# Source tidying across the recurrence, output-projection and feed-forward stages: semaphore declarations, a mask-merge helper, a store and a load helper's signature

A Trainium2 kernel in raw Bass, reviewed for correctness before it was run.

## The reference

~~~python
import numpy as np
import jax
import jax.numpy as jnp
from jax import lax
D_MODEL = 1024
BATCH = 1
SEQ = 2048
DEPTH = 1
N_MIXERS = 3
NORM_EPS = 1e-6
NEG_INF = -1e30
RWKV_HEAD_DIM = 64
RWKV_HEADS = D_MODEL // RWKV_HEAD_DIM
DECAY_LORA = 64
ICLR_LORA = 64
VALUE_LORA = 32
GATE_LORA = 128
RWKV_GN_EPS = 64e-5
N_RWKV_LAYERS = len(range(0, DEPTH, N_MIXERS))
N_VRES = N_RWKV_LAYERS - 1
NSA_HEADS = 16
NSA_KV_GROUPS = 2
NSA_HEAD_DIM = D_MODEL // NSA_HEADS
CMP_BLOCK = 32
CMP_STRIDE = 16
CMP_HIDDEN = 256
SLC_BLOCK = 64
SLC_TOPK = 16
WINDOW = 512
Q_BLOCK = 128
FORCE_BONUS = 1e4
NSA_IN_DIM = NSA_HEADS * NSA_HEAD_DIM + 6 * NSA_KV_GROUPS * NSA_HEAD_DIM + 3 * NSA_HEADS
N_NSA_LAYERS = len(range(1, DEPTH, N_MIXERS))
GLA_HEADS = 4
GLA_KEY_DIM = D_MODEL // 2
GLA_VAL_DIM = D_MODEL
GLA_GATE_LORA = 16
GLA_TAU = 16.0
GLA_CHUNK = 64
GLA_NORM_EPS = 1e-5
GLA_IN_DIM = 2 * GLA_KEY_DIM + 2 * GLA_VAL_DIM + GLA_GATE_LORA
N_GLA_LAYERS = len(range(2, DEPTH, N_MIXERS))
D_FF = 2816
FFN_CONV = 3
kernel_name = 'hybrid_rwkv7_nsa_gla_convffn'
def rms_norm(x, g, eps=NORM_EPS):
    x32 = x.astype(jnp.float32)
    y = x32 * lax.rsqrt(jnp.mean(x32 * x32, axis=-1, keepdims=True) + eps)
    return (y * g.astype(jnp.float32)).astype(x.dtype)
def shift_right(x, n):
    return jnp.pad(x, ((0, 0), (n, 0), (0, 0)))[:, :x.shape[1]]
def rwkv7_step(state, inp):
    r, w, k, v, a, b = inp
    sa = jnp.einsum('bhij,bhj->bhi', state, a)
    state = state * w[:, :, None, :] + sa[..., None] * b[:, :, None, :] + v[..., None] * k[:, :, None, :]
    y = jnp.einsum('bhij,bhj->bhi', state, r)
    return state, y
def rwkv7_time_mix(x, mu, w_rkv, w0, w1, w2, a0, a1, a2, g1, g2, k_k, k_a, r_k, ln_w, ln_b, w_o, v_first, vres):
    B, S, D = x.shape
    H, N = RWKV_HEADS, RWKV_HEAD_DIM
    f32 = jnp.float32
    xx = shift_right(x, 1) - x
    xr, xw, xk, xv, xa, xg = (x + xx * mu[c] for c in range(6))
    r = xr @ w_rkv[0]
    k = xk @ w_rkv[1]
    v = xv @ w_rkv[2]
    w = -jax.nn.softplus(-(w0 + jnp.tanh(xw @ w1) @ w2)) - 0.5
    decay = jnp.exp(-jnp.exp(w.astype(f32)))
    a = jax.nn.sigmoid(a0 + (xa @ a1) @ a2)
    g = jax.nn.sigmoid(xg @ g1) @ g2
    if vres is None:
        v_first = v
    else:
        v0, v1, v2 = vres
        v = v + (v_first - v) * jax.nn.sigmoid(v0 + (xv @ v1) @ v2)
    kk = (k * k_k).reshape(B, S, H, N).astype(f32)
    kk = kk / jnp.maximum(jnp.linalg.norm(kk, axis=-1, keepdims=True), 1e-12)
    k = k * (1 + (a - 1) * k_a)
    heads = lambda t: t.reshape(B, S, H, N).astype(f32)
    r_h, k_h, v_h, a_h = heads(r), heads(k), heads(v), heads(a)
    seq_major = lambda t: jnp.swapaxes(t, 0, 1)
    xs = (seq_major(r_h), seq_major(heads(decay)), seq_major(k_h), seq_major(v_h),
          seq_major(-kk), seq_major(kk * a_h))
    _, y = lax.scan(rwkv7_step, jnp.zeros((B, H, N, N), f32), xs)
    y = seq_major(y)
    mean = jnp.mean(y, axis=-1, keepdims=True)
    var = jnp.var(y, axis=-1, keepdims=True)
    y = ((y - mean) * lax.rsqrt(var + RWKV_GN_EPS)).reshape(B, S, D) * ln_w + ln_b
    bonus = jnp.sum(r_h * k_h * r_k, axis=-1, keepdims=True) * v_h
    out = (y + bonus.reshape(B, S, D)).astype(x.dtype) * g
    return out @ w_o, v_first
def cmp_to_slc_overlap(n_cmp, n_slc):
    start = np.arange(n_cmp) * CMP_STRIDE
    end = start + CMP_BLOCK - 1
    s_start = np.arange(n_slc) * SLC_BLOCK
    s_end = s_start + SLC_BLOCK - 1
    return ((end[:, None] >= s_start[None, :]) & (start[:, None] <= s_end[None, :])).astype(np.float32)
def nsa_mix(x, w_in, cmp_w1, cmp_b1, cmp_w2, cmp_pe, w_o):
    B, S, _ = x.shape
    H, G, dh = NSA_HEADS, NSA_KV_GROUPS, NSA_HEAD_DIM
    hpg = H // G
    f32 = jnp.float32
    q, kv, gates = jnp.split(x @ w_in, [H * dh, H * dh + 6 * G * dh], axis=-1)
    q = q.reshape(B, S, G, hpg, dh) * (dh ** -0.5)
    kv = kv.reshape(B, S, 6, G, dh)
    k_cmp, v_cmp, k_slc, v_slc, k_win, v_win = (kv[:, :, c] for c in range(6))
    gates = jax.nn.sigmoid(gates.reshape(B, S, G, hpg, 3))
    n_cmp = (S - CMP_BLOCK) // CMP_STRIDE + 1
    tok = np.arange(n_cmp)[:, None] * CMP_STRIDE + np.arange(CMP_BLOCK)[None, :]
    def compress(t, c):
        blk = t[:, tok] + cmp_pe[c][:, None, :]
        blk = jnp.swapaxes(blk, 2, 3).reshape(B, n_cmp, G, CMP_BLOCK * dh)
        return jax.nn.gelu(blk @ cmp_w1[c] + cmp_b1[c]) @ cmp_w2[c]
    kc, vc = compress(k_cmp, 0), compress(v_cmp, 1)
    cmp_end = jnp.asarray(tok[:, -1], jnp.int32)
    n_slc = S // SLC_BLOCK
    top_n = min(SLC_TOPK, n_slc)
    overlap = jnp.asarray(cmp_to_slc_overlap(n_cmp, n_slc))
    to_blocks = lambda t: jnp.transpose(t.reshape(B, n_slc, SLC_BLOCK, G, dh), (0, 3, 1, 2, 4))
    ks_b, vs_b = to_blocks(k_slc), to_blocks(v_slc)
    gather = jax.vmap(jax.vmap(lambda blocks, ix: blocks[ix]))
    blk_id = jnp.arange(n_slc, dtype=jnp.int32)
    in_blk = jnp.arange(SLC_BLOCK, dtype=jnp.int32)
    pad = ((0, 0), (WINDOW, 0), (0, 0), (0, 0))
    kw, vw = jnp.pad(k_win, pad), jnp.pad(v_win, pad)
    win_off = jnp.arange(WINDOW + Q_BLOCK, dtype=jnp.int32) - WINDOW
    def query_block(qb):
        t0 = qb * Q_BLOCK
        pos_q = t0 + jnp.arange(Q_BLOCK, dtype=jnp.int32)
        qc = lax.dynamic_slice_in_dim(q, t0, Q_BLOCK, axis=1)
        gc = lax.dynamic_slice_in_dim(gates, t0, Q_BLOCK, axis=1)
        vis = cmp_end[None, :] <= pos_q[:, None]
        s = jnp.einsum('bqghd,bngd->bghqn', qc, kc).astype(f32)
        p_cmp = jax.nn.softmax(jnp.where(vis, s, NEG_INF), axis=-1) * jnp.any(vis, axis=-1)[:, None]
        o_cmp = jnp.einsum('bghqn,bngd->bqghd', p_cmp.astype(vc.dtype), vc)
        imp = jnp.einsum('bghqn,nj->bgqj', p_cmp, overlap)
        cur = pos_q // SLC_BLOCK
        causal = blk_id[None, :] * SLC_BLOCK <= pos_q[:, None]
        forced = (blk_id[None, :] == 0) | (blk_id[None, :] == cur[:, None]) | (blk_id[None, :] == cur[:, None] - 1)
        score = jnp.where(causal, imp + FORCE_BONUS * forced, NEG_INF)
        _, idx = lax.top_k(score, top_n)
        kg, vg = gather(ks_b, idx), gather(vs_b, idx)
        tok_pos = idx[..., None] * SLC_BLOCK + in_blk
        s = jnp.einsum('bqghd,bgqnld->bghqnl', qc, kg).astype(f32)
        s = jnp.where(tok_pos[:, :, None] <= pos_q[:, None, None], s, NEG_INF)
        p = jax.nn.softmax(s.reshape(*s.shape[:4], -1), axis=-1)
        o_slc = jnp.einsum('bghqm,bgqmd->bqghd', p.astype(vg.dtype),
                           vg.reshape(B, G, Q_BLOCK, top_n * SLC_BLOCK, dh))
        kwc = lax.dynamic_slice_in_dim(kw, t0, WINDOW + Q_BLOCK, axis=1)
        vwc = lax.dynamic_slice_in_dim(vw, t0, WINDOW + Q_BLOCK, axis=1)
        pos_k = t0 + win_off
        wmask = ((pos_k[None, :] <= pos_q[:, None]) & (pos_k[None, :] > pos_q[:, None] - WINDOW)
                 & (pos_k[None, :] >= 0))
        s = jnp.einsum('bqghd,bkgd->bghqk', qc, kwc).astype(f32)
        p = jax.nn.softmax(jnp.where(wmask, s, NEG_INF), axis=-1)
        o_win = jnp.einsum('bghqk,bkgd->bqghd', p.astype(vwc.dtype), vwc)
        o = gc[..., 0:1] * o_cmp + gc[..., 1:2] * o_slc + gc[..., 2:3] * o_win
        return o.reshape(B, Q_BLOCK, H * dh)
    out = lax.map(query_block, jnp.arange(S // Q_BLOCK, dtype=jnp.int32))
    out = jnp.swapaxes(out, 0, 1).reshape(B, S, H * dh)
    return out @ w_o
def gla_step(state, inp):
    qe_c, kd_c, v_c, dec_c = inp
    o_c = jnp.einsum('bihd,bhdv->bihv', qe_c, state)
    state = dec_c[..., None] * state + jnp.einsum('bjhd,bjhv->bhdv', kd_c, v_c)
    return state, o_c
def gla_mix(x, w_in, a_up, a_bias, norm_w, w_o):
    B, S, D = x.shape
    H = GLA_HEADS
    dk, dv = GLA_KEY_DIM // H, GLA_VAL_DIM // H
    C = GLA_CHUNK
    nc = S // C
    f32 = jnp.float32
    q, k, v, r, a_dn = jnp.split(x @ w_in, [GLA_KEY_DIM, 2 * GLA_KEY_DIM, 2 * GLA_KEY_DIM + GLA_VAL_DIM,
                                            2 * GLA_KEY_DIM + 2 * GLA_VAL_DIM], axis=-1)
    q = (q.reshape(B, nc, C, H, dk) * (dk ** -0.5)).astype(f32)
    k = k.reshape(B, nc, C, H, dk).astype(f32)
    v = v.reshape(B, nc, C, H, dv).astype(f32)
    log_a = jax.nn.log_sigmoid((a_dn @ a_up + a_bias).astype(f32)) / GLA_TAU
    b = jnp.cumsum(log_a.reshape(B, nc, C, H, dk), axis=2)
    b_last = b[:, :, -1:]
    qe = q * jnp.exp(b)
    ke = k * jnp.exp(-b)
    kd = k * jnp.exp(b_last - b)
    A = jnp.einsum('bnihd,bnjhd->bnhij', qe, ke)
    A = jnp.where(jnp.tril(jnp.ones((C, C), bool)), A, 0.0)
    o_intra = jnp.einsum('bnhij,bnjhv->bnihv', A, v)
    decay = jnp.exp(b_last[:, :, 0])
    xs = tuple(jnp.moveaxis(t, 1, 0) for t in (qe, kd, v, decay))
    _, o_inter = lax.scan(gla_step, jnp.zeros((B, H, dk, dv), f32), xs)
    o = (o_intra + jnp.moveaxis(o_inter, 0, 1)).reshape(B, S, H, dv)
    o = o * lax.rsqrt(jnp.mean(o * o, axis=-1, keepdims=True) + GLA_NORM_EPS) * norm_w.astype(f32)
    o = o * jax.nn.silu(r.reshape(B, S, H, dv).astype(f32))
    return o.reshape(B, S, GLA_VAL_DIM).astype(x.dtype) @ w_o
def conv_ffn(x, w_in, conv_w, conv_b, w_out):
    gate, up = jnp.split(x @ w_in, 2, axis=-1)
    gate = sum(conv_w[FFN_CONV - 1 - s] * shift_right(gate, s) for s in range(FFN_CONV)) + conv_b
    return (jax.nn.silu(gate) * up) @ w_out
def setup_inputs(seed: int = 0) -> dict:
    key = jax.random.key(seed)
    ks = iter(jax.random.split(key, 40))
    def nrm(shape, scale):
        return scale * jax.random.normal(next(ks), shape, jnp.float32)
    D, F = D_MODEL, D_FF
    R, V, NN, NG = N_RWKV_LAYERS, N_VRES, N_NSA_LAYERS, N_GLA_LAYERS
    H, N = RWKV_HEADS, RWKV_HEAD_DIM
    dh = NSA_HEAD_DIM
    gla_dv = GLA_VAL_DIM // GLA_HEADS
    return {
        'x': nrm((BATCH, SEQ, D), 1.0),
        'norm_g': 1.0 + nrm((DEPTH, 4, D), 0.02),
        'ffn_w_in': nrm((DEPTH, D, 2 * F), D ** -0.5),
        'ffn_conv_w': nrm((DEPTH, FFN_CONV, F), FFN_CONV ** -0.5),
        'ffn_conv_b': nrm((DEPTH, F), 0.02),
        'ffn_w_out': nrm((DEPTH, F, D), F ** -0.5),
        'rwkv_mu': jax.random.uniform(next(ks), (R, 6, D), jnp.float32),
        'rwkv_w_rkv': nrm((R, 3, D, D), D ** -0.5),
        'rwkv_w0': nrm((R, D), 0.5),
        'rwkv_w1': nrm((R, D, DECAY_LORA), D ** -0.5),
        'rwkv_w2': nrm((R, DECAY_LORA, D), 0.1 * DECAY_LORA ** -0.5),
        'rwkv_a0': nrm((R, D), 0.5),
        'rwkv_a1': nrm((R, D, ICLR_LORA), D ** -0.5),
        'rwkv_a2': nrm((R, ICLR_LORA, D), 0.1 * ICLR_LORA ** -0.5),
        'rwkv_g1': nrm((R, D, GATE_LORA), D ** -0.5),
        'rwkv_g2': nrm((R, GATE_LORA, D), GATE_LORA ** -0.5),
        'rwkv_k_k': 0.85 + nrm((R, D), 0.05),
        'rwkv_k_a': 1.0 + nrm((R, D), 0.05),
        'rwkv_r_k': nrm((R, H, N), 0.1),
        'rwkv_ln_w': 1.0 + nrm((R, D), 0.02),
        'rwkv_ln_b': nrm((R, D), 0.02),
        'rwkv_w_o': nrm((R, D, D), D ** -0.5),
        'rwkv_v0': nrm((V, D), 0.5),
        'rwkv_v1': nrm((V, D, VALUE_LORA), D ** -0.5),
        'rwkv_v2': nrm((V, VALUE_LORA, D), 0.1 * VALUE_LORA ** -0.5),
        'nsa_w_in': nrm((NN, D, NSA_IN_DIM), D ** -0.5),
        'nsa_cmp_w1': nrm((NN, 2, CMP_BLOCK * dh, CMP_HIDDEN), (CMP_BLOCK * dh) ** -0.5),
        'nsa_cmp_b1': nrm((NN, 2, CMP_HIDDEN), 0.02),
        'nsa_cmp_w2': nrm((NN, 2, CMP_HIDDEN, dh), CMP_HIDDEN ** -0.5),
        'nsa_cmp_pe': nrm((NN, 2, CMP_BLOCK, dh), 0.1),
        'nsa_w_o': nrm((NN, NSA_HEADS * dh, D), (NSA_HEADS * dh) ** -0.5),
        'gla_w_in': nrm((NG, D, GLA_IN_DIM), D ** -0.5),
        'gla_a_up': nrm((NG, GLA_GATE_LORA, GLA_KEY_DIM), GLA_GATE_LORA ** -0.5),
        'gla_a_bias': nrm((NG, GLA_KEY_DIM), 0.5),
        'gla_norm_w': 1.0 + nrm((NG, gla_dv), 0.02),
        'gla_w_o': nrm((NG, GLA_VAL_DIM, D), GLA_VAL_DIM ** -0.5),
    }
def reference(x, norm_g, ffn_w_in, ffn_conv_w, ffn_conv_b, ffn_w_out,
              rwkv_mu, rwkv_w_rkv, rwkv_w0, rwkv_w1, rwkv_w2, rwkv_a0, rwkv_a1, rwkv_a2,
              rwkv_g1, rwkv_g2, rwkv_k_k, rwkv_k_a, rwkv_r_k, rwkv_ln_w, rwkv_ln_b, rwkv_w_o,
              rwkv_v0, rwkv_v1, rwkv_v2,
              nsa_w_in, nsa_cmp_w1, nsa_cmp_b1, nsa_cmp_w2, nsa_cmp_pe, nsa_w_o,
              gla_w_in, gla_a_up, gla_a_bias, gla_norm_w, gla_w_o):
    h = x
    v_first = None
    for i in range(DEPTH):
        kind, j = i % N_MIXERS, i // N_MIXERS
        y = rms_norm(h, norm_g[i, 0])
        if kind == 0:
            vres = None if j == 0 else (rwkv_v0[j - 1], rwkv_v1[j - 1], rwkv_v2[j - 1])
            y, v_first = rwkv7_time_mix(y, rwkv_mu[j], rwkv_w_rkv[j], rwkv_w0[j], rwkv_w1[j], rwkv_w2[j],
                                        rwkv_a0[j], rwkv_a1[j], rwkv_a2[j], rwkv_g1[j], rwkv_g2[j],
                                        rwkv_k_k[j], rwkv_k_a[j], rwkv_r_k[j], rwkv_ln_w[j], rwkv_ln_b[j],
                                        rwkv_w_o[j], v_first, vres)
        elif kind == 1:
            y = nsa_mix(y, nsa_w_in[j], nsa_cmp_w1[j], nsa_cmp_b1[j], nsa_cmp_w2[j], nsa_cmp_pe[j], nsa_w_o[j])
        else:
            y = gla_mix(y, gla_w_in[j], gla_a_up[j], gla_a_bias[j], gla_norm_w[j], gla_w_o[j])
        h = h + rms_norm(y, norm_g[i, 1])
        y = conv_ffn(rms_norm(h, norm_g[i, 2]), ffn_w_in[i], ffn_conv_w[i], ffn_conv_b[i], ffn_w_out[i])
        h = h + rms_norm(y, norm_g[i, 3])
    return h
_drawn_inputs = setup_inputs
def setup_inputs(seed=0):
    import zlib
    import numpy as np
    out = dict(_drawn_inputs(seed))
    spreads = {}
    factors = {'ffn_conv_b': 5.01,
     'rwkv_w1': 5.391,
     'rwkv_w2': 5.367,
     'rwkv_k_k': 5.465,
     'rwkv_ln_w': 3.553,
     'rwkv_ln_b': 3.615}
    for name, (base, spread) in spreads.items():
        noise = np.random.default_rng([zlib.crc32(name.encode()), seed]).standard_normal(out[name].shape)
        drawn = base * np.exp(spread * noise) if base else spread * noise
        out[name] = jnp.asarray(drawn.astype(out[name].dtype))
    for name, factor in factors.items():
        out[name] = (out[name] * factor).astype(out[name].dtype)
    return out
~~~

## The kernel before

This version passed the check below.

Parts that the change does not touch are left out, as marked.

~~~python
import concourse.bass as bass
from concourse import mybir
from contextlib import ExitStack
import numpy as np
f32 = mybir.dt.float32
f16 = mybir.dt.float16
bf16 = mybir.dt.bfloat16
u32 = mybir.dt.uint32
f32r = mybir.dt.float32r
ALU = mybir.AluOpType
ACT = mybir.ActivationFunctionType
P = 128
D = 1024
S = 2048
KC = D // P
HD = 64
C = 128
NCH = S // C
LW, LA, LG = 64, 64, 128
F = 2816
FC = F // P
NORM_EPS = 1e-6
GN_EPS = 64e-5
CREDIT = 64
DECAY = float(np.exp(-0.5))
G0, MU, W0, A0, K_K, K_A, R_K, LN_W, LN_B, G2 = 0, 8, 56, 64, 72, 80, 88, 96, 104, 112
NV = 120
SA, SR, SB, SK, SV, SG, SBV, SM, SE = 0, 128, 256, 384, 512, 640, 768, 896, 897
ROW = 898
class Consts:
    pass
def constants(nc, ctx, a):
    k = Consts()
    sb = lambda n, s, d=f32: ctx.enter_context(nc.sbuf_tensor(n, s, d))
# ... lines 35 to 40 left out
    with ExitStack() as c:
        rows = c.enter_context(nc.sbuf_tensor("vec_rows", [P, P], f32))
        pv = c.enter_context(nc.psum_tensor("pv", [P, P], f32))
        sem = lambda n: c.enter_context(nc.semaphore(n))
        rows_loaded, built, transposed, copied = sem("rows_loaded"), sem("built"), sem("transposed"), sem("copied")
        with nc.Block() as block:
            @block.sync
            def _(sp):
# ... lines 49 to 51 left out
                for at, v in lots:
                    sp.dma_start(rows[at:at + KC, :], v.rearrange("(c p) -> c p", p=P)).then_inc(rows_loaded, 16)
                sp.dma_start(rows[R_K:R_K + KC, :],
                             a["rwkv_r_k"][0, :, :].rearrange("(c h) n -> c (h n)", h=2)).then_inc(rows_loaded, 16)
# ... lines 56 to 77 left out
            def _(dve):
                dve.wait_ge(transposed, 1)
                nc.vector.tensor_copy(k.vec[:, :], pv[:, 0:NV]).then_inc(copied, 1)
                dve.wait_ge(copied, 1)
                nc.vector.tensor_scalar(k.w0_half[:, :], k.vec[:, W0:W0 + KC], 0.5, None, ALU.mult).then_inc(copied, 1)
                nc.vector.tensor_scalar(k.a0_half[:, :], k.vec[:, A0:A0 + KC], 0.5, None, ALU.mult).then_inc(copied, 1)
                nc.vector.tensor_scalar(k.one_less_ka[:, :], k.vec[:, K_A:K_A + KC], -1.0, 1.0,
                                        ALU.mult, ALU.add).then_inc(copied, 1)
                dve.wait_ge(copied, 4)
    return k
def project(nc, k, a, scratch):
    T = 256
    NT = S // T
    TB = T // P
    assert TB == T // C
    x_rows = a["x"][0, :, :].rearrange("(n p) d -> n p d", p=P)
    with ExitStack() as c:
        sb = lambda n, s, d=f32: c.enter_context(nc.sbuf_tensor(n, s, d))
        ps = lambda n: c.enter_context(nc.psum_tensor(n, [P, 512], f32))
        sem = lambda n: nc.alloc_semaphore(name=n)
# ... lines 98 to 144 left out
        with nc.Block() as block:
# ... lines 146 to 264 left out
            def _(dve):
                V = nc.vector
# ... lines 267 to 301 left out
                def tile(tt, last):
                    blend(tt, 1, 1)
                    dve.wait_ge(kk_ready, CREDIT + KC * tt)
                    for p in range(KC):
                        dve.wait_ge(ss_ready, CREDIT + KC * tt + p + 1)
                        V.tensor_scalar(rnorm[:, p, :], pS[:, 0:T], 1e-24, None, ALU.max).then_inc(ss_taken, 1)
                    blend(tt, 2, 4)
                    blend(tt, 3, 5)
# ... lines 310 to 383 left out
            def _(pe):
                T_ = nc.tensor
# ... lines 386 to 462 left out
def recur(nc, k, scratch, gated):
    Q = 4
    NBK = 2
    GROUPS = ((0, 1), (2, 3))
    QP = KC // Q
    QH = 2 * QP
    LEVELS = [2, 4, 8, 16, 32, 64]
    MASKED = 4
    NI = NCH
    with ExitStack() as c:
        sb = lambda n, s, d=f32: c.enter_context(nc.sbuf_tensor(n, s, d))
        sem = lambda n: nc.alloc_semaphore(name=n)
# ... lines 475 to 488 left out
        U = [sb(f"U{q}", [P, QP, P]) for q in range(Q)]
# ... lines 490 to 503 left out
        bank = [[c.enter_context(nc.psum_tensor(f"bank{q}_{j}", [P, 512], f32)) for j in range(NBK)] for q in range(Q)]
# ... lines 505 to 512 left out
        NF = len(fills)
# ... lines 514 to 518 left out
        def csem(n):
            credited.append(sem(n))
            return credited[-1]
        ends = {"centred": 1, "var": 2}
# ... lines 523 to 528 left out
        def wait_taken(eng, q, i, name):
            e, n = nth(name, i)
            eng.wait_ge(took[e][q], CREDIT + per[e] * i + n)
        def wait_filled(eng, q, i, name):
            n = ends[name] if type(i) is int and i == NI else place(name) + 1
            eng.wait_ge(filled[q], CREDIT + NF * i + n)
        def wait_bank(eng, q, i, name, *needs):
            n = place(name)
            for e in ("act", "dve"):
                counts = [nth(f)[1] for f in needs if nth(f)[0] == e]
                last, its = fills[n - NBK]
                if its == e:
                    counts.append(nth(last)[1] - (per[e] if n < NBK else 0))
                if counts:
                    eng.wait_ge(took[e][q], CREDIT + per[e] * i + max(counts))
        rows_loaded = [csem(f"rowsB_loaded{u}") for u in range(2)]
        expanded = csem("expanded"); lT_ready = [csem(f"lT_ready{q}") for q in range(Q)]
        tT_ready = [csem(f"tT_ready{q}") for q in range(Q)]; rhs16_ready = [csem(f"rhs16_ready{q}") for q in range(Q)]
        scale_ready = [csem(f"scale_ready{g}") for g in range(2)]; z_scaled = [csem(f"z_scaled{q}") for q in range(Q)]
        masks = sem("masks"); cleared = sem("cleared")
        held = sem("held")
        yn_ready = csem("yn_ready"); ya_ready = csem("ya_ready"); gated_ready = csem("gated_ready"); yg_ready = csem("yg_ready")
        yg_stored = csem("yg_stored")
        flat = lambda t: t[:, :, :, :, :].rearrange("p g a h d -> p (g a h d)")
        set_up = {}
        def wait_set_up(eng):
            eng.wait_ge(masks, set_up["masks"])
            eng.wait_ge(cleared, set_up["cleared"])
        rounds = ["tok0", "tok1", "centred", "bk0", "var", "bk1", "mv", "t"]
        rounds += [f"{kind}{m}" for m in LEVELS for kind in ("u", "w", "wT") if (kind, m) != ("w", LEVELS[-1])]
        rounds += ["z0", "r0", "d0", "r1", "d1", "w1T", "U", "zn", "Y"]
        LAG = 9
        def all_steps(eng, do):
            def step(i, u, first=False):
                for n, name in enumerate(rounds):
                    do(name, i, u, GROUPS[0], 0)
                    if n >= LAG:
                        do(rounds[n - LAG], i, u, GROUPS[1], 1)
                    elif not first:
                        do(rounds[n - LAG], i - 1, 1 - u, GROUPS[1], 1)
            step(0, 0, first=True)
            with eng.Fori(0, NI // 2 - 1) as j:
                step(2 * j + 1, 1)
# ... lines 572 to 582 left out
        with nc.Block() as block:
            @block.gpsimd
            def _(pool):
                G = nc.gpsimd
# ... lines 587 to 591 left out
                for j, op in ((0, ALU.is_gt), (1, ALU.is_ge)):
                    v = causal[:, j * C:(j + 1) * C]
                    G.affine_select(out=v, in_=v, pattern=[[1, C]], compare_op=op, fill=0.0, base=0,
                                    channel_multiplier=-1).then_inc(masks, 1); n += 1
                for table, part, sizes in ((lower, 0, LEVELS[:MASKED]), (upper, 1, [1] + LEVELS[:MASKED])):
                    for j, m in enumerate(sizes):
                        v = table[:, j, :].rearrange("p (b e x) -> p b e x", e=2, x=m)
                        G.memset(v[:, :, 1 - part, :], 0.0).then_inc(masks, 1); n += 1
                        v = v[:, :, part, :]
                        row0 = m * (1 - part)
                        G.affine_select(out=v, in_=v, pattern=[[-2 * m, C // (2 * m)], [0, m]], compare_op=ALU.is_ge,
                                        fill=0.0, base=-row0, channel_multiplier=1).then_inc(masks, 1); n += 1
# ... lines 604 to 614 left out
                def finish(i, slot, qs):
                    for q in qs:
                        pool.wait_ge(yn_ready, CREDIT + Q * i + q + 1)
                        pairs = slice(q * QP, (q + 1) * QP)
                        if q == qs[0]:
                            pool.wait_ge(yg_stored, CREDIT + 16 * Q * i)
                        G.tensor_tensor(yg[q][:, :, :], yc[q][:, :, :], yn[q][:, :, :], ALU.mult).then_inc(ya_ready, 1)
                        pool.wait_ge(ya_ready, CREDIT + Q * i + q + 1)
                        G.tensor_tensor(yg[q][:, :, :], yg[q][:, :, :], rows[slot][:, pairs, SG:SG + C], ALU.mult)\
                         .then_inc(gated_ready, 1)
                        pool.wait_ge(gated_ready, CREDIT + Q * i + q + 1)
                        G.tensor_tensor(yg[q][:, :, :], yg[q][:, :, :], rows[slot][:, pairs, SBV:SBV + C], ALU.add)\
                         .then_inc(yg_ready, 1)
                    pool.wait_ge(yg_ready, CREDIT + Q * i + qs[-1] + 1)
                with pool.Fori(0, NI // 2) as j:
                    for u in range(2):
                        i = 2 * j + u
                        wait_rows(pool, i, u)
                        for qs in GROUPS:
                            wait_filled(pool, qs[-1], i - 1, "k1")
                            pool.sem_inc(held, 1)
                            for q in qs:
                                for p in range(QP):
                                    for h in range(2):
                                        part = slice(h * HD, (h + 1) * HD)
                                        G.tensor_copy(arx[q][part, p, h, :], rows[u][part, q * QP + p, SA:SB])\
                                            .then_inc(expanded, 1)
# ... lines 642 to 656 left out
            def _(sp):
                def store(i):
                    for q in range(Q):
                        sp.wait_ge(yg_ready, CREDIT + Q * i + q + 1)
                        sp.dma_start(gated[bass.ds(i, 1), q * QP:(q + 1) * QP, :, :].rearrange("o p q r -> q (o p) r"),
                                     yg[q][:, :, :]).then_inc(yg_stored, 16)
                def load(i, u):
                    sp.wait_ge(yg_ready, CREDIT + Q * i)
                    sp.dma_start(rows[u][:, :, :], scratch[bass.ds(i, 1), :, :, :].rearrange("o p q r -> q (o p) r"))\
                      .then_inc(rows_loaded[u], 16)
# ... lines 667 to 677 left out
            def _(act):
# ... lines 679 to 683 left out
                def do(name, i, u, qs, g):
                    for q in qs:
# ... lines 686 to 690 left out
                        elif name == "centred":
                            act.wait_ge(ya_ready, CREDIT + Q * (i - 1) + q + 1)
                            wait_filled(act, q, i, "centred")
                            got = bank_of(q, "centred")[:, 0:QP * C].rearrange("p (a t) -> p a t", t=C)
# ... lines 695 to 717 left out
                            copy(q, i, "w1T", w1T[q][:, :, :],
                                 bank_of(q, "w1T")[:, 0:QP * C].rearrange("p (a t) -> p a t", t=C))
                        elif name == "Y":
                            copy(q, i, "Y", y[q][:, :, :],
                                 bank_of(q, "Y")[:, 0:QP * C].rearrange("p (a t) -> p a t", t=C))
                wait_set_up(act)
                all_steps(act, do)
                do("centred", NI, 0, range(Q), 0)
                do("var", NI, 0, range(Q), 0)
            @block.vector
            def _(dve):
                V = nc.vector
                by_head = lambda b: b[:, :].rearrange("p (h t) -> p h t", t=C)
                both_masks = causal[:, :].bitcast(u32).unsqueeze(1).to_broadcast([P, 2, 2 * C])
                def grow(q, m, table, mask, b, part):
                    dve.sem_inc(held, 1)
                    if m < 32:
                        V.copy_predicated(table[:, :, :], mask.bitcast(u32).unsqueeze(1).to_broadcast([P, QH, C]),
                                          by_head(b)).then_inc(took["dve"][q], 1)
                        return
                    for at in range(0, C, 2 * m):
                        down, across = slice(at + m * (1 - part), at + m * (2 - part)), slice(at + m * part, at + m * (1 + part))
                        last = V.tensor_scalar(table[down, :, across], by_head(b)[down, :, across], 1.0, None, ALU.mult)
                    last.then_inc(took["dve"][q], 1)
                def do(name, i, u, qs, g):
                    if name == "w1T":
                        pairs = slice(qs[0] * QP, (qs[-1] + 1) * QP)
                        wait_rows(dve, i, u)
                        dve.wait_ge(scale_ready[g], CREDIT + 2 * i)
                        V.tensor_tensor(scale[g][:, :, :], scale[g][:, :, :], rows[u][:, pairs, SM:SM + 1], ALU.mult)\
                         .then_inc(scale_ready[g], 1)
                        dve.wait_ge(scale_ready[g], CREDIT + 2 * i + 1)
                        for n, q in enumerate(qs):
                            wait_taken(dve, q, i - 1, "zn")
                            wait_filled(dve, q, i, "d1")
                            for p in range(QP):
                                V.scalar_tensor_tensor(
                                    out=z[q][:, p, :], in0=zt[q][:, p, :], scalar=scale[g][:, n * QP + p, :],
                                    in1=k.ones_head[:, :], op0=ALU.mult, op1=ALU.mult).then_inc(z_scaled[q], 1)
                        for q in qs:
                            dve.wait_ge(z_scaled[q], CREDIT + QP * (i + 1))
                        V.tensor_copy(scale[g][:, :, :], rows[u][:, pairs, SE:SE + 1]).then_inc(scale_ready[g], 1)
                        return
                    for q in qs:
# ... lines 762 to 771 left out
                        elif name == "u2":
                            wait_taken(dve, q, i, "var")
                            V.reciprocal(yn[q][:, :, :], yn[q][:, :, :]).then_inc(yn_ready, 1)
                        elif name[0] == "w":
                            m = int(name.lstrip("wT"))
# ... lines 777 to 824 left out
            def _(pe):
                T = nc.tensor
# ... lines 827 to 832 left out
                def do(name, i, u, qs, g):
                    if name == "tok0":
                        wait_rows(pe, i, u)
                    for q in qs:
# ... lines 837 to 927 left out
                        elif name == "Y":
                            wait_bank(pe, q, i, "Y")
                            b = bank_of(q, "Y")
                            for p in range(QP):
                                cols = slice(p * C, (p + 1) * C)
                                T.matmul(b[:, cols], z[q][:, p, :], rows[u][:, q * QP + p, SR:SR + C],
                                         start=True, stop=False, skip_group_check=True)
                                for of, att, last in (("U", att_b, False), ("V", att_k, True)):
                                    for h in range(2):
                                        part = slice(h * HD, (h + 1) * HD)
                                        left = U[q][:, p, part] if of == "U" else tok[q][:, p, 2, part]
                                        mm = T.matmul(b[part, cols], left, att[q][:, p, h, C:2 * C],
                                                      start=False, stop=last, skip_group_check=True)
                            mm.then_inc(filled[q], 1)
# ... lines 942 to 945 left out
def attend_out(nc, k, a, gated, h_dram, y2_dram):
    NB = S // P
    HALVES = D // 512
    HI, LO = 0, 1
    PASSES = ((HI, HI), (HI, LO), (LO, HI))
    x_rows = a["x"][0, :, :].rearrange("(n p) d -> n p d", p=P)
    w_dram = a["rwkv_w_o"][0, :, :].rearrange("(c p) f -> p c f", p=P)
    with ExitStack() as c:
        sb = lambda n, s, d=f32: c.enter_context(nc.sbuf_tensor(n, s, d))
        ps = lambda n: c.enter_context(nc.psum_tensor(n, [P, 512], f32))
        sem = lambda n: nc.alloc_semaphore(name=n)
# ... lines 957 to 964 left out
        rs = [sb(f"rs{s}", [P, 1]) for s in range(2)]
        ss2 = [sb(f"ss2_{s}", [P, 1]) for s in range(2)]
        rs2 = [sb(f"rs2_{s}", [P, 1]) for s in range(2)]
        h = [sb(f"h{s}", [P, D]) for s in range(2)]
        hn = [sb(f"hn{s}", [P, D]) for s in range(2)]
        y2_raw = sb("y2_raw", [P, KC, P])
        y2 = [sb(f"y2_{s}", [P, 2, KC, P], f32r) for s in range(2)]
        eps = sb("eps_c", [P, 1])
        pO = [[ps(f"pO{s}_{j}") for j in range(HALVES)] for s in range(2)]
        pT = [[ps(f"pT{s}_{j}") for j in range(2)] for s in range(2)]
        credited = []
        def csem(n):
            credited.append(sem(n))
            return credited[-1]
        g_loaded = [csem(f"g_loaded{s}") for s in range(2)]; xr_loaded = [csem(f"xr_loaded{s}") for s in range(2)]
        g_hi = csem("g_hi"); g_lo = csem("g_lo")
        o_made = csem("o_ready"); squared = csem("squared"); mean1 = csem("mean1"); root1 = csem("root1")
        rs_ready = csem("rs_ready"); scaled = csem("scaled"); h_ready = csem("h_ready"); squared2 = csem("squared2")
        root2 = csem("root2"); rs2_ready = csem("rs2_ready"); hn_ready = csem("hn_ready")
        t_made = csem("t_ready"); y2_made = csem("y2_made"); y2_hi = csem("y2_hi"); y2_lo = csem("y2_lo")
        h_stored = [csem(f"h_stored{s}") for s in range(2)]; y2_stored = [csem(f"y2_stored{s}") for s in range(2)]
        w_loaded = [sem(f"wo_loaded{q}") for q in range(KC)]; w_hi = sem("wo_hi"); w_lo = sem("wo_lo"); eps_set = sem("eps_set")
        post_loaded = sem("post_g_loaded")
        with nc.Block() as block:
            @block.gpsimd
            def _(pool):
                for s in credited:
                    pool.sem_inc(s, CREDIT)
        def steps(eng, step):
            step(0, 0, first=True)
            with eng.Fori(0, NB // 2 - 1) as j:
                step(2 * j + 1, 1)
                step(2 * j + 2, 0)
            step(NB - 1, 1, last=True)
        with nc.Block() as block:
            @block.sync
            def _(sp):
                def load_g(n, s):
                    sp.dma_start(g_raw[s][:, :, :], gated[bass.ds(n + 1, 1), :, :, :].rearrange("o p q r -> q (o p) r"))\
                      .then_inc(g_loaded[s], 16)
                def load_x(n, s):
                    sp.dma_start(xr[s][:, :], x_rows[bass.ds(n, 1), :, :].rearrange("o p d -> p (o d)"))\
                      .then_inc(xr_loaded[s], 16)
                def step(n, s, first=False, load=True):
# ... lines 1009 to 1011 left out
                    if not first:
                        sp.wait_ge(y2_lo, CREDIT + n)
                        sp.dma_start(y2_dram[:, :, :, bass.ds((n - 1) * P, P)], y2[1 - s][:, :, :, :].bitcast(f32))\
                          .then_inc(y2_stored[1 - s], 16)
                    sp.wait_ge(h_ready, CREDIT + 2 * (n + 1))
                    sp.dma_start(h_dram[bass.ds(n, 1), :, :].rearrange("o p d -> p (o d)"), h[s][:, :])\
                      .then_inc(h_stored[s], 16)
                    if load:
                        load_x(n + 2, s)
                load_g(0, 0)
                for q in range(KC):
                    sp.dma_start(w_raw[:, q, :], w_dram[:, q, :]).then_inc(w_loaded[q], 16)
                load_x(0, 0)
                sp.dma_start(post_g[:, :], a["norm_g"][0, 1:2, :].to_broadcast([P, D])).then_inc(post_loaded, 16)
                load_g(1, 1)
                load_x(1, 1)
                step(0, 0, first=True)
                with sp.Fori(0, NB // 2 - 2) as j:
                    step(2 * j + 1, 1)
                    step(2 * j + 2, 0)
                step(NB - 3, 1)
                step(NB - 2, 0, load=False)
                step(NB - 1, 1, load=False)
                sp.wait_ge(y2_lo, CREDIT + NB)
                sp.dma_start(y2_dram[:, :, :, (NB - 1) * P:NB * P], y2[1][:, :, :, :].bitcast(f32)).then_inc(y2_stored[1], 16)
                for s in range(2):
                    sp.wait_ge(h_stored[s], CREDIT + 16 * (NB // 2))
                    sp.wait_ge(y2_stored[s], CREDIT + 16 * (NB // 2))
            @block.gpsimd
            def _(pool):
                nc.gpsimd.memset(eps[:, :], NORM_EPS).then_inc(eps_set, 1)
                with pool.Fori(0, NB // 2) as j:
                    for s in range(2):
                        pool.wait_ge(y2_hi, CREDIT + 2 * j + s + 1)
                        nc.gpsimd.tensor_tensor(y2[s][:, LO, :, :], y2_raw[:, :, :], y2[s][:, HI, :, :].bitcast(f32),
                                                ALU.subtract).then_inc(y2_lo, 1)
            @block.tensor
            def _(pe):
                def transposes(n, s):
                    pe.wait_ge(hn_ready, CREDIT + n + 1)
                    pe.wait_ge(y2_made, CREDIT + 2 * (n - 1))
                    for i in range(2):
                        for q in range(4):
                            mm = nc.tensor.transpose(pT[s][i][:, q * P:(q + 1) * P],
                                                     hn[s][:, (4 * i + q) * P:(4 * i + q + 1) * P], k.ident[:, :])
                        mm.then_inc(t_made, 1)
                def step(n, s, first=False, last=False):
                    pe.wait_ge(g_lo, CREDIT + n + 1)
                    pe.wait_ge(scaled, CREDIT + 2 * (n - 1))
                    if first:
                        for q in range(KC):
                            pe.wait_ge(w_lo, q + 1)
                            for half in range(HALVES):
                                for j, (x, y) in enumerate(PASSES):
# ... lines 1066 to 1079 left out
                steps(pe, step)
                transposes(NB - 1, 1)
            @block.scalar
            def _(act):
# ... lines 1084 to 1087 left out
                def high_y2(n, s):
                    act.wait_ge(y2_made, CREDIT + 2 * (n + 1))
                    act.wait_ge(y2_stored[s], CREDIT + 8 * (n - s))
                    nc.scalar.activation(y2[s][:, HI, :, :], y2_raw[:, :, :], ACT.Copy).then_inc(y2_hi, 1)
                def step(n, s, first=False, last=False):
                    if not last:
# ... lines 1094 to 1111 left out
                    if not first:
                        high_y2(n - 1, 1 - s)
                act.wait_ge(eps_set, 1)
                high(0, 0)
                for q in range(KC):
                    act.wait_ge(w_loaded[q], 16)
                    nc.scalar.activation(w[:, HI, q, :], w_raw[:, q, :], ACT.Copy).then_inc(w_hi, 1)
                steps(act, step)
                high_y2(NB - 1, 1)
            @block.vector
            def _(dve):
                V = nc.vector
# ... lines 1124 to 1134 left out
                def step(n, s, first=False, last=False):
# ... lines 1136 to 1143 left out
                    for half in range(HALVES):
                        cols = slice(half * 512, (half + 1) * 512)
                        V.scalar_tensor_tensor(out=h[s][:, cols], in0=pO[s][half][:, :], scalar=rs[s][:, :],
                                               in1=post_g[:, cols], op0=ALU.mult, op1=ALU.mult).then_inc(scaled, 1)
                    dve.wait_ge(xr_loaded[s], CREDIT + 8 * (n + 2 - s))
                    for half in range(HALVES):
                        cols = slice(half * 512, (half + 1) * 512)
                        dve.wait_ge(scaled, CREDIT + 2 * n + half + 1)
                        V.tensor_tensor(h[s][:, cols], h[s][:, cols], xr[s][:, cols], ALU.add).then_inc(h_ready, 1)
# ... lines 1153 to 1157 left out
                    dve.wait_ge(t_made, CREDIT + 2 * (n - 1))
                    V.tensor_scalar(hn[s][:, :], h[s][:, :], rs2[s][:, :], None, ALU.mult).then_inc(hn_ready, 1)
                low(0, 0)
                for q in range(KC):
                    dve.wait_ge(w_hi, q + 1)
                    V.tensor_tensor(w[:, LO, q, :], w_raw[:, q, :], w[:, HI, q, :].bitcast(f32), ALU.subtract)\
                     .then_inc(w_lo, 1)
                dve.wait_ge(post_loaded, 16)
                steps(dve, step)
                take_y2(NB - 1, 1)
def ffn(nc, k, a, h_dram, y2_dram, out):
    T = 512
    NT = S // T
    TB = T // P
    HALVES = D // 512
    ITEMS = 2 * FC
    HI, LO = 0, 1
    PASSES = ((HI, HI), (HI, LO), (LO, HI))
# ... lines 1176 to 1178 left out
    with ExitStack() as c:
        sb = lambda n, s, d=f32: c.enter_context(nc.sbuf_tensor(n, s, d))
        sem = lambda n: nc.alloc_semaphore(name=n)
        post_g = sb("post_g3", [P, D])
        y2 = sb("y2_split", [P, 2, KC, T], f32r)
        w_raw = [sb(f"w_raw{s}", [P, 2, KC * P]) for s in range(2)]
        w = [sb(f"w_split{s}", [P, 2, 2, KC * P], f32r) for s in range(2)]
        acts = sb("acts", [P, FC, T])
        act = [sb(f"act_split{s}", [P, 2, T], f32r) for s in range(2)]
        halo = sb("halo", [P, FC, 2])
        gate = [sb(f"gate{s}", [P, T + 2]) for s in range(2)]
        conv = [sb(f"conv{s}", [P, T]) for s in range(2)]
        conv_rows = sb("conv_rows", [4 * FC, P])
        conv_vec = sb("conv_vec", [P, 4, FC])
        o_sb = sb("o_sb", [P, TB, D])
        hb = sb("hb", [P, TB, D])
        squares = [sb(f"squares_f{s}", [P, 512]) for s in range(2)]
        ss = sb("ss_f", [P, TB, HALVES]); ss_sum = sb("ss_sum", [P, TB]); rs = sb("rs_f", [P, TB]); eps = sb("eps_f", [P, 1])
        po = [[c.enter_context(nc.psum_tensor(f"po{b}_{h}", [P, 512], f32)) for h in range(HALVES)] for b in range(TB)]
        pg, pu = [po[s][0] for s in range(2)], [po[s][1] for s in range(2)]
        credited = []
        def csem(n):
            credited.append(sem(n))
            return credited[-1]
        w_out_loaded = [csem(f"w_out_loaded{s}") for s in range(2)]; w_in_loaded = [csem(f"w_in_loaded{s}") for s in range(2)]
        y2_loaded = sem("y2_loaded"); hb_loaded = sem("hb_loaded"); stored = sem("out_stored")
        hi_made = csem("w_hi_made"); lo_made = csem("w_lo_made"); item_done = csem("item_done")
        act_hi_made = csem("act_hi_made"); act_lo_made = csem("act_lo_made")
        gate_made = csem("gate_made"); gate_copied = csem("gate_copied"); halo_in = csem("halo_in")
        halo_out = csem("halo_out"); conv0 = csem("conv0"); conv1 = csem("conv1"); conv2 = csem("conv2")
        silu_ready = csem("silu_ready"); act_ready = csem("act_ready")
        o_made = csem("o_made"); squared = csem("squared_f"); taken = csem("taken_f"); summed = csem("summed_f")
        root = csem("root_f"); rs_ready = csem("rs_ready_f"); scaled = csem("scaled_f"); out_ready = csem("out_ready")
        conv_loaded = sem("conv_loaded"); conv_t = sem("conv_t"); set_up = sem("set_up_f"); post_loaded = sem("post_loaded")
        held = sem("held_f")
        with nc.Block() as block:
            @block.gpsimd
            def _(pool):
                for s in credited:
                    pool.sem_inc(s, CREDIT)
        with nc.Block() as block:
            @block.sync
            def _(sp):
                def load_in(m, f, s, slot_sem=None):
                    sp.wait_ge(lo_made, CREDIT + m - 1)
                    sp.dma_start(w_raw[s][:, 0, :].rearrange("p (c f) -> p c f", f=P), w_in[:, :, bass.ts(f, P)])\
                      .then_inc(w_in_loaded[s], 16)
                    sp.dma_start(w_raw[s][:, 1, :].rearrange("p (c f) -> p c f", f=P), w_in[:, :, bass.ds(f * P + F, P)])\
                      .then_inc(w_in_loaded[s], 16)
                sp.dma_start(conv_rows[0:3 * FC, :], a["ffn_conv_w"][0, :, :].rearrange("w (c p) -> (w c) p", p=P))\
                  .then_inc(conv_loaded, 16)
                sp.dma_start(conv_rows[3 * FC:4 * FC, :], a["ffn_conv_b"][0, :].rearrange("(c p) -> c p", p=P))\
                  .then_inc(conv_loaded, 16)
                with sp.Fori(0, NT) as tt:
                    m0 = ITEMS * tt
                    with sp.Fori(0, FC // 2) as g:
                        for s in range(2):
                            load_in(m0 + 2 * g + s, 2 * g + s, s)
                    with sp.Fori(0, FC // 2) as g:
                        for s in range(2):
                            f = 2 * g + s
                            sp.wait_ge(lo_made, CREDIT + m0 + FC + f - 1)
                            sp.dma_start(w_raw[s][:, 0, :], w_out[bass.ds(f, 1), :, :].rearrange("o p d -> p (o d)"))\
                              .then_inc(w_out_loaded[s], 16)
                load_in(ITEMS * NT, 0, 0)
            @block.gpsimd
            def _(pool):
                nc.gpsimd.memset(eps[:, :], NORM_EPS).then_inc(set_up, 1)
                nc.gpsimd.memset(halo[:, :, :], 0.0).then_inc(set_up, 1)
                for q in range(KC):
                    pool.dma_start(y2[:, :, q, :].bitcast(f32), y2_dram[:, :, q, 0:T]).then_inc(y2_loaded, 16)
                pool.dma_start(post_g[:, :], a["norm_g"][0, 3:4, :].to_broadcast([P, D])).then_inc(post_loaded, 16)
                def tile(tt, last):
                    if not last:
                        for q in range(KC):
                            pool.wait_ge(item_done, CREDIT + ITEMS * tt + FC + 2 * q)
                            pool.sem_inc(held, 1)
                            pool.dma_start(y2[:, :, q, :].bitcast(f32), y2_dram[:, :, q, bass.ds((tt + 1) * T, T)])\
                                .then_inc(y2_loaded, 16)
                    pool.wait_ge(hb_loaded, 16 * (tt + 1))
                    pool.wait_ge(rs_ready, CREDIT + tt + 1)
                    pool.sem_inc(held, 1)
                    for b in range(TB):
                        nc.gpsimd.tensor_scalar(o_sb[:, b, :], o_sb[:, b, :], rs[:, b:b + 1], None, ALU.mult)\
                            .then_inc(scaled, 1)
                        pool.wait_ge(scaled, CREDIT + TB * tt + b + 1)
# ... lines 1265 to 1278 left out
                for s in range(2):
                    pool.wait_ge(w_in_loaded[s], CREDIT + 32 * (FC // 2 * NT + 1 - s))
            @block.tensor
            def _(pe):
# ... lines 1283 to 1285 left out
                with pe.Fori(0, NT) as tt:
                    with pe.Fori(0, FC // 2) as g:
                        for s in range(2):
# ... lines 1289 to 1293 left out
                            pe.wait_ge(taken, CREDIT + HALVES * (TB * (tt - 1) + s + 1))
                            for part, bank in ((0, pg[s]), (1, pu[s])):
                                if part == 1:
                                    pe.wait_ge(act_ready, CREDIT + n - 1)
                                for q in range(KC):
                                    for j, (x, y) in enumerate(PASSES):
                                        mm = nc.tensor.matmul(bank[:, :], w[s][:, x, part, q * P:(q + 1) * P],
                                                              y2[:, y, q, :], start=(q == 0 and j == 0),
                                                              stop=(q == KC - 1 and j == 2))
                                mm.then_inc((gate_made, item_done)[part], 1)
                    def outputs(f, s, first=False, last=False):
                        pe.wait_ge(lo_made, CREDIT + ITEMS * tt + FC + f + 1)
# ... lines 1306 to 1333 left out
            def _(sc):
                def hi_in(m, n, s):
                    sc.wait_ge(w_in_loaded[s], CREDIT + 32 * (n + 1))
                    sc.wait_ge(item_done, CREDIT + m - 1)
                    nc.scalar.activation(w[s][:, HI, :, :], w_raw[s][:, :, :], ACT.Copy).then_inc(hi_made, 1)
                def hi_out(tt, f, g, s):
                    sc.wait_ge(w_out_loaded[s], CREDIT + 16 * (FC // 2 * tt + g + 1))
                    sc.wait_ge(item_done, CREDIT + ITEMS * tt + FC + f - 1)
                    nc.scalar.activation(w[s][:, HI, 0, :], w_raw[s][:, 0, :], ACT.Copy).then_inc(hi_made, 1)
# ... lines 1343 to 1381 left out
            def _(dve):
                V = nc.vector
# ... lines 1384 to 1394 left out
                def conv_gate(tt, f, s):
# ... lines 1396 to 1398 left out
                    V.tensor_scalar(gate[s][:, 0:2], halo[:, bass.ds(f, 1), :].rearrange("p o t -> p (o t)"),
                                    1.0, None, ALU.mult).then_inc(halo_in, 1)
                    dve.wait_ge(gate_copied, CREDIT + n + 1)
                    dve.wait_ge(act_ready, CREDIT + n - 1)
# ... lines 1403 to 1452 left out
def trunk(nc: bass.Bass, a, out):
    scratch = nc.dram_tensor("scratch_rows", [NCH, KC, P, ROW], f32, kind="Internal").ap()
    gated = nc.dram_tensor("gated", [NCH + 1, KC, P, C], f32, kind="Internal").ap()
    h_dram = nc.dram_tensor("h_dram", [S // P, P, D], f32, kind="Internal").ap()
    y2_dram = nc.dram_tensor("y2_dram", [P, 2, KC, S], f32, kind="Internal").ap()
# ... lines 1458 to 1467 left out
_INS = ["x", "norm_g", "ffn_w_in", "ffn_conv_w", "ffn_conv_b", "ffn_w_out", "rwkv_mu", "rwkv_w_rkv", "rwkv_w0",
        "rwkv_w1", "rwkv_w2", "rwkv_a0", "rwkv_a1", "rwkv_a2", "rwkv_g1", "rwkv_g2", "rwkv_k_k", "rwkv_k_a",
        "rwkv_r_k", "rwkv_ln_w", "rwkv_ln_b", "rwkv_w_o"]
def kernel(**inputs):
# ... lines 1472 to 1477 left out
    for name in _INS:
        a = _np.ascontiguousarray(inputs[name])
        arrays[f"in_{name}_dram"] = a
        args[name] = nc.dram_tensor(f"in_{name}_dram", a.shape, _mybir.dt.from_np(a.dtype), kind="ExternalInput").ap()
    out = nc.dram_tensor("out_0_dram", (1, S, D), _mybir.dt.float32, kind="ExternalOutput").ap()
# ... lines 1483 to 1486 left out
~~~

## The change

The change shortens overlong lines in `recur`, `attend_out` and `ffn` by splitting chained assignments and one chained DMA call over two lines. It also drops the unused `slot_sem` parameter of the feed-forward weight loader `load_in`. The instruction streams, the semaphores and the order in which they are allocated should stay as they were.

~~~diff
--- before.py
+++ after.py
@@ -546,9 +546,10 @@
         tT_ready = [csem(f"tT_ready{q}") for q in range(Q)]; rhs16_ready = [csem(f"rhs16_ready{q}") for q in range(Q)]
         scale_ready = [csem(f"scale_ready{g}") for g in range(2)]; z_scaled = [csem(f"z_scaled{q}") for q in range(Q)]
         masks = sem("masks"); cleared = sem("cleared")
         held = sem("held")
-        yn_ready = csem("yn_ready"); ya_ready = csem("ya_ready"); gated_ready = csem("gated_ready"); yg_ready = csem("yg_ready")
+        yn_ready = csem("yn_ready"); ya_ready = csem("ya_ready"); gated_ready = csem("gated_ready")
+        yg_ready = csem("yg_ready")
         yg_stored = csem("yg_stored")
         flat = lambda t: t[:, :, :, :, :].rearrange("p g a h d -> p (g a h d)")
         set_up = {}
         def wait_set_up(eng):
@@ -735,9 +736,10 @@
                         V.copy_predicated(table[:, :, :], mask.bitcast(u32).unsqueeze(1).to_broadcast([P, QH, C]),
                                           by_head(b)).then_inc(took["dve"][q], 1)
                         return
                     for at in range(0, C, 2 * m):
-                        down, across = slice(at + m * (1 - part), at + m * (2 - part)), slice(at + m * part, at + m * (1 + part))
+                        down = slice(at + m * (1 - part), at + m * (2 - part))
+                        across = slice(at + m * part, at + m * (1 + part))
                         last = V.tensor_scalar(table[down, :, across], by_head(b)[down, :, across], 1.0, None, ALU.mult)
                     last.then_inc(took["dve"][q], 1)
                 def do(name, i, u, qs, g):
                     if name == "w1T":
@@ -982,9 +984,10 @@
         rs_ready = csem("rs_ready"); scaled = csem("scaled"); h_ready = csem("h_ready"); squared2 = csem("squared2")
         root2 = csem("root2"); rs2_ready = csem("rs2_ready"); hn_ready = csem("hn_ready")
         t_made = csem("t_ready"); y2_made = csem("y2_made"); y2_hi = csem("y2_hi"); y2_lo = csem("y2_lo")
         h_stored = [csem(f"h_stored{s}") for s in range(2)]; y2_stored = [csem(f"y2_stored{s}") for s in range(2)]
-        w_loaded = [sem(f"wo_loaded{q}") for q in range(KC)]; w_hi = sem("wo_hi"); w_lo = sem("wo_lo"); eps_set = sem("eps_set")
+        w_loaded = [sem(f"wo_loaded{q}") for q in range(KC)]; w_hi = sem("wo_hi"); w_lo = sem("wo_lo")
+        eps_set = sem("eps_set")
         post_loaded = sem("post_g_loaded")
         with nc.Block() as block:
             @block.gpsimd
             def _(pool):
@@ -1032,9 +1035,10 @@
                 step(NB - 3, 1)
                 step(NB - 2, 0, load=False)
                 step(NB - 1, 1, load=False)
                 sp.wait_ge(y2_lo, CREDIT + NB)
-                sp.dma_start(y2_dram[:, :, :, (NB - 1) * P:NB * P], y2[1][:, :, :, :].bitcast(f32)).then_inc(y2_stored[1], 16)
+                sp.dma_start(y2_dram[:, :, :, (NB - 1) * P:NB * P], y2[1][:, :, :, :].bitcast(f32))\
+                  .then_inc(y2_stored[1], 16)
                 for s in range(2):
                     sp.wait_ge(h_stored[s], CREDIT + 16 * (NB // 2))
                     sp.wait_ge(y2_stored[s], CREDIT + 16 * (NB // 2))
             @block.gpsimd
@@ -1199,9 +1203,10 @@
         credited = []
         def csem(n):
             credited.append(sem(n))
             return credited[-1]
-        w_out_loaded = [csem(f"w_out_loaded{s}") for s in range(2)]; w_in_loaded = [csem(f"w_in_loaded{s}") for s in range(2)]
+        w_out_loaded = [csem(f"w_out_loaded{s}") for s in range(2)]
+        w_in_loaded = [csem(f"w_in_loaded{s}") for s in range(2)]
         y2_loaded = sem("y2_loaded"); hb_loaded = sem("hb_loaded"); stored = sem("out_stored")
         hi_made = csem("w_hi_made"); lo_made = csem("w_lo_made"); item_done = csem("item_done")
         act_hi_made = csem("act_hi_made"); act_lo_made = csem("act_lo_made")
         gate_made = csem("gate_made"); gate_copied = csem("gate_copied"); halo_in = csem("halo_in")
@@ -1218,9 +1223,9 @@
                     pool.sem_inc(s, CREDIT)
         with nc.Block() as block:
             @block.sync
             def _(sp):
-                def load_in(m, f, s, slot_sem=None):
+                def load_in(m, f, s):
                     sp.wait_ge(lo_made, CREDIT + m - 1)
                     sp.dma_start(w_raw[s][:, 0, :].rearrange("p (c f) -> p c f", f=P), w_in[:, :, bass.ts(f, P)])\
                       .then_inc(w_in_loaded[s], 16)
                     sp.dma_start(w_raw[s][:, 1, :].rearrange("p (c f) -> p c f", f=P), w_in[:, :, bass.ds(f * P + F, P)])\
~~~

## The check

The check is the build for the chip, then a run in the instruction-level simulator with its race detector on. The run must end, and the outputs must be finite and agree with the reference within bounds. The ways it can end:

A. it passes
B. a data race: two accesses to the same memory (SBUF, PSUM or DRAM) that nothing orders, a PSUM bank conflict among them
C. a semaphore race: a wait that different increments can meet, or an increment or clear that is not ordered with a wait and can change what the wait sees
D. deadlock or hang: instructions wait on each other for ever, whether the build finds the cycle, the simulator stops, or the run times out
E. NaN or inf turns up in an output or on the way
F. wrong values: finite, but they differ from the reference by more than the check allows
G. a read of memory that was never written or still holds another tile's data, or an access out of bounds
H. the build refuses the kernel: no space, an operand or instruction that the hardware rules do not allow, or a check of the builder such as low-precision accumulation
I. the chip stops the program with an error

## The review, before the run

The version before passed, so the question is whether any edited line changes an emitted instruction, an allocation order, an operand or a wait.

**Semaphore allocation, `recur`.** `yg_ready = csem("yg_ready")` moves to its own line after `gated_ready`. `csem` appends to `credited`, so order could matter for the credit instructions. The sequence remains yn, ya, gated, yg, then `yg_stored`. Every name still gets exactly one `csem`, hence one `CREDIT` of 64. The users still match: Pool increments `yg_ready` once per quarter, so four per chunk `i`, and the store waits `CREDIT + Q * i + q + 1` with Q = 4. Safe.

**Semaphore allocation, `attend_out`.** `eps_set = sem("eps_set")` follows `w_lo` as before. It uses `sem`, not `csem`, so it carries no credit, and its wait is `act.wait_ge(eps_set, 1)` against one memset increment. Safe.

**Semaphore allocation, `ffn`.** `w_out_loaded` is still built before `w_in_loaded`, both through `csem`, two entries each. Both lines sit after the definition of `csem`. Safe.

**`grow`, the place where a slip would alter data.** The tuple assignment becomes two assignments with the same expressions; neither right-hand side reads the other's target.
- For m = 32, `at` is 0 and 64. Part 0 gives `down` 32:64 and 96:128, with `across` 0:32 and 64:96. Part 1 exchanges the two.
- For m = 64, `at` is 0 only. Part 0 gives `down` 64:128 and `across` 0:64.
- These are the same blocks as before, starting on partitions 0, 32, 64 or 96, and input and output use the same `down`.
- `last` is still assigned inside the loop, and `last.then_inc(took["dve"][q], 1)` is still outside it. That is one increment per call, equal to the `copy_predicated` branch, so the `per["dve"]` counts hold.

**Final y2 store.** The backslash follows the closing parenthesis of `dma_start`, and `.then_inc(y2_stored[1], 16)` continues that expression, so the increment stays on this DMA.
- With NB = 16, slot 1 is stored in steps for tiles 1, 3, …, 13, which is seven stores. The final store for tile 15 makes eight, or 128.
- The closing wait is `CREDIT + 16 * (NB // 2)`, also 128 above the credit.
- Slot 0 takes tiles 0, 2, …, 14, also eight.
- The wait `y2_lo >= CREDIT + NB` still precedes the store and orders it behind both halves of the split. Safe.

**`load_in(m, f, s)`.** Its body never named `slot_sem`. The whole SP block of `ffn` is visible, and the helper is local to it. It has two callers, `load_in(m0 + 2 * g + s, 2 * g + s, s)` and `load_in(ITEMS * NT, 0, 0)`, each with three positional arguments, so no call can raise a TypeError.
- FC = 22 and NT = 4, so each slot gets 11 × 4 = 44 in-loop loads of two DMAs. Slot 0 gets one extra.
- Pool's last wait is `CREDIT + 32 * (FC // 2 * NT + 1 - s)`: 45 × 32 for slot 0 and 44 × 32 for slot 1. Both match.
- The extra load waits `lo_made >= CREDIT + 175`, within the 176 items of the stage.

**Memory, layouts and numerics.** No tensor, PSUM bank, dtype, access pattern or engine assignment is touched. SBUF use, bank reuse, written bits, accumulation flags and rounding therefore stay as in the passing version. No instruction is added or removed, so the race detector sees the same program.

**Syntax.** New lines carry the indentation of their neighbours, and brackets close on every split line. Tensor and semaphore names are explicit strings, so nothing is derived from line numbers or variable names in the shown code.

**Least trust.** The two slices in `grow` deserve the least trust, since an exchanged `part` factor would silently corrupt the inverse. Compared term by term, they are equal. The omitted lines are unchanged, and none of them can call the SP-local loader.

Chances: A 97%, B 0.5%, C 0.5%, D 0.5%, E 0.2%, F 0.5%, G 0.2%, H 0.5%, I 0.1%.

Forecast: A

## The result

The version passed the check.

## Which parts matter

Each of these was run through the same check:

- the change without its part at lines 550 to 550 (from `yn_ready = csem("yn_ready"); ya_ready = csem("ya_ready"); gated_ready `) of the kernel before: passed the check
- the change without its part at lines 986 to 986 (from `w_loaded = [sem(f"wo_loaded{q}") for q in range(KC)]; w_hi = sem("wo_h`) of the kernel before: passed the check
- the change without its part at lines 1036 to 1036 (from `sp.dma_start(y2_dram[:, :, :, (NB - 1) * P:NB * P], y2[1][:, :, :, :].`) of the kernel before: passed the check

## Why

The change passes because no edited line alters an instruction, an operand, a wait count or the order of allocation. This is read from the diff; no listing of the built program before and after is shown.

**Semaphore declarations.** `csem` appends to `credited`, and every entry there gets `CREDIT` = 64 from Pool before the stage's main block (shown for `attend_out` and `ffn`). What must survive a split line is the kind of each semaphore and its single allocation.

In `recur`, `yg_ready` stays a `csem`, made after `gated_ready` and before `yg_stored`. Its waits, such as `sp.wait_ge(yg_ready, CREDIT + Q * i + q + 1)`, count from the credit.

In `attend_out`, `eps_set` stays a plain `sem`, waited on with `act.wait_ge(eps_set, 1)`. Written as `csem`, it would start at 64, so that wait would pass before the memset of `eps` and order nothing (not run). In `ffn`, `w_out_loaded` still comes before `w_in_loaded`, both credited.

**The merge helper `grow`.** The tuple assignment became two statements, and neither expression uses the other's target.

- At m = 32, `at` takes 0 and 64. Part 0 gives `down` 32:64 and 96:128 with `across` 0:32 and 64:96; part 1 swaps them.
- At m = 64, `at` takes only 0. Part 0 gives `down` 64:128 and `across` 0:64.

These are the old blocks. Exchanging the `part` factors in one line would have copied other blocks than these, most likely giving wrong values (not run).

`last.then_inc(took["dve"][q], 1)` stays outside the loop, so each call still makes one increment. Indented into the loop, it would make two at m = 32, and later waits on `took` could pass early (not run).

**The last y2 store.** The backslash keeps `.then_inc(y2_stored[1], 16)` on the same `dma_start`. The SP steps run n = 0 to 15, and each step after the first stores tile n - 1. Slot 1 therefore gets tiles 1, 3, …, 13 from the steps and tile 15 from this line.

That is eight stores, or 128 above the credit, which is what `sp.wait_ge(y2_stored[s], CREDIT + 16 * (NB // 2))` asks. Had the increment been lost, the slot's count would be 112 above the credit, short of what that wait asks (not run).

**The loader `load_in`.** `slot_sem` was never used in the body. Both callers pass three positional arguments: `load_in(m0 + 2 * g + s, 2 * g + s, s)` and `load_in(ITEMS * NT, 0, 0)`. A caller still passing the removed argument would have raised a Python error at build (not run).

**What the runs decide.** The whole change passed. Leaving out the part at line 550, at line 986 or at line 1036 also passed, so the old and new forms of those three lines are both acceptable to the check.

The edits to `grow`, to the `ffn` declarations and to `load_in` were never left out singly. They were present in all four passing runs, and the old forms of all three stood in the kernel that passed before the change. That the built programs are identical is inferred from the text.

## On a chip

The change adds no question of its own for a chip run, because by reading it emits the same instructions; that rests on the code. The page "ScalarE: Activation LUTs" gives `exp` and `sqrt` measured errors of up to 165 and 58 ULP on trn2 for inputs in [1, 2), so the numerical margin on silicon is a separate matter, the same before and after.

## The review in hindsight

The review was right. The deciding step was to treat each edit as a question of sameness: which expressions, which kind of semaphore, which allocation order. It worked out both slices of `grow` for m = 32 and m = 64, and it noted that "`last.then_inc(took["dve"][q], 1)` is still outside it".

It also counted the increments behind two closing waits. It found eight stores per slot against `CREDIT + 16 * (NB // 2)`, and 45 or 44 loads of two DMAs against Pool's closing wait in `ffn`.

For the removed parameter it used the scope of `load_in`, local to an SP block shown in full, so no omitted line could call it. No real flaw shows. Its sentence "the race detector sees the same program" is a deduction from the text, and the passing runs agree with it.

## What to carry to other kernels

For a change that only reshapes lines, check sameness item by item: each semaphore keeps its kind (credited or plain), its place in the allocation order and its one declaration. Check that each completion increment stays attached to its own instruction and on the same side of the loop. When a tuple assignment is split, see that no right-hand side reads a target just assigned; when a parameter is dropped, list every caller within its scope.
